# A change to a kernel

A Trainium2 kernel in raw Bass. Each change is traced through the code before it is run; then its result is given, and at the end why.

## The inputs

From the reference program:

~~~python
D_MODEL = 1024
BATCH = 1
SEQ = 256
DEPTH = 1
CHUNK = 64
EPS = 1e-6
RWKV_HEAD = 64
RWKV_HEADS = 8
RWKV_WIDTH = RWKV_HEADS * RWKV_HEAD
DECAY_LORA = 64
ICLR_LORA = 64
GATE_LORA = 128
GN_EPS = 64e-5
MLSTM_HEADS = 4
MLSTM_DK = 64
MLSTM_DV = 128
MLSTM_QK = MLSTM_HEADS * MLSTM_DK
MLSTM_WIDTH = MLSTM_HEADS * MLSTM_DV
CONV_WIDTH = 4
GATE_SOFTCAP = 15.0
MIX_WIDTH = RWKV_WIDTH + MLSTM_WIDTH
RWKV_COLS = 3 * RWKV_WIDTH + DECAY_LORA + ICLR_LORA + GATE_LORA
MLSTM_COLS = 2 * MLSTM_QK + 2 * MLSTM_WIDTH + 2 * MLSTM_HEADS
IN_COLS = RWKV_COLS + MLSTM_COLS
N_GROUPS = 4
EXPERTS_PER_GROUP = 8
N_EXPERTS = N_GROUPS * EXPERTS_PER_GROUP
TOP_K = 2
D_EXPERT = 256
DEPTH_2 = 2
N_EVEN = (DEPTH_2 + 1) // 2
N_ODD = DEPTH_2 // 2
GLA_HEADS = 4
GLA_DK = 64
GLA_DV = 128
GLA_RANK = 16
GLA_TAU = 16.0
GLA_CHUNK = 64
GLA_QK = GLA_HEADS * GLA_DK
GLA_V = GLA_HEADS * GLA_DV
SWA_HEADS = 8
SWA_KV_HEADS = 2
SWA_HEAD_DIM = 64
SWA_GROUP = SWA_HEADS // SWA_KV_HEADS
WINDOW = 128
def setup_inputs(seed=0):
    out = dict(first_inputs(seed))
    for name, value in second_inputs(seed + 1).items():
        if name != "x":
            out[name + "_2"] = value
    return out
def setup_inputs(seed=0):
    import zlib
    import numpy as np
    out = dict(_drawn_inputs(seed))
    spreads = {}
    factors = {'ada_b': 4.535,
     'mix_norm_w': 8.0,
     'rwkv_w_up': 25.304,
     'rwkv_k_k': 200.0,
     'rwkv_k_a': 4.478,
     'rwkv_gn_w': 64.0,
     'rwkv_gn_b': 200.0,
     'mlstm_conv_b': 200.0,
     'mlstm_i_b': 64.0,
     'mlstm_hn_w': 64.0,
     'ffn_norm_w': 34.528,
     'moe_b_group': 64.0,
     'moe_b_router': 64.0,
     'final_norm_w': 2.718,
     'gla_b_gate_2': 8.0,
     'gla_norm_w_2': 23.933,
     'attn_sinks_2': 200.0,
     'rwkv_w0': 8.0,
     'mlstm_conv_w': 8.0,
     'mlstm_f_b': 8.0,
     'ada_b_2': 2.956,
     'rel_bias_2': 20.594,
     'pool_scale_2': 5.947}
    for name, (base, spread) in spreads.items():
        noise = np.random.default_rng([zlib.crc32(name.encode()), seed]).standard_normal(out[name].shape)
        drawn = base * np.exp(spread * noise) if base else spread * noise
        out[name] = __import__('jax').numpy.asarray(drawn.astype(out[name].dtype))
    for name, factor in factors.items():
        out[name] = (out[name] * factor).astype(out[name].dtype)
    return out
~~~

## The kernel

This version passes the check below. Parts that the changes do not touch are left out, as marked.

~~~python
from contextlib import ExitStack
import concourse.bass as bass
from concourse import mybir
F32 = mybir.dt.float32
BF16 = mybir.dt.bfloat16
F32R = mybir.dt.float32r
I32 = mybir.dt.int32
ALU = mybir.AluOpType
ACT = mybir.ActivationFunctionType
AX_X = mybir.AxisListType.X
P = 128
D = 1024
SEQ = 256
TT = SEQ // P
KT = D // P
CH = 64
NC = SEQ // CH
EPS = 1e-6
GN_EPS = 64e-5
DECAY = 0.6065306597126334
RW_TILES = 14
IN_SLOTS = 13
NE = 32
FE = 256
SLOT = 2048
RING = 8
CAP = 15.0
NG, EG = 4, 8
# ... lines 29 to 38 stand in the diff
N_PIECES = 96
FF_SLOTS = 4
GLA_H, GLA_DV = 4, 128
SWA_H = 8
N_BUCKETS, MAX_DIST, WINDOW = 32, 128, 128
BIG = -1e30
STEP = {
    "c.ident": 7, "c.zeros": 16, "n.rstd0": 1, "n.rstd1": 2, "c.masks": 39, "m.rs": 1, "r.zero": 5, "r.rkp":
    7, "r.kh": 8, "r.kend": 9, "y.rs0": 1, "y.rs1": 2, "y.free": 4, "y.const": 15, "q.rstd0": 1, "q.rstd1": 2, "f.rstd0": 1,
    "bn.rstd0": 1, "f.rstd1": 2, "bn.rstd1": 2, "bp.zero": 3, "bp.len": 9, "bg.rs": 1, "bg.lo": 4, "l0.rstd0":
    1, "l0.rstd1": 2, "pn.rstd0": 1, "pn.rstd1": 2, "pp.zero": 3, "pp.g": 8, "l1.rstd0": 1, "l1.rstd1": 2,
    "z.rstd0": 1, "z.rstd1": 2, "c.sig": 1, "n.sq0": 1, "n.sq1": 2, "n.a": 6, "w.col7": 1, "w.col8": 2,
    "m.lf": 4, "w.col9": 3, "m.sig": 5, "w.col10": 4, "w.col11": 5, "m.exp": 7, "w.col12": 6, "w.col0": 7,
    "w.col1": 8, "w.col2": 9, "w.col3": 10, "w.col4": 11, "w.col5": 12, "w.col6": 13, "r.u": 2, "r.sqrt": 3,
    "r.sig": 11, "r.gtok": 12, "r.exp": 15, "r.pad": 19, "r.tok": 21, "i.a": 40, "o.hT0": 4, "o.hT1": 8,
    "q.sq0": 1, "q.sq1": 2, "q.a": 6, "e.lgt": 1, "e.expg": 2, "e.expd": 3, "f.sq0": 1, "bn.sq0": 1, "f.sq1": 2, "bn.sq1":
    2, "bn.a": 6, "bg.glr": 1, "bg.zb": 3, "bg.ln": 6, "bg.exp": 8, "bg.pad": 10, "bg.ket": 11, "bp.a": 13,
    "bs.hi0": 1, "bs.hi1": 2, "bs.exp0": 3, "bs.hi2": 6, "bs.exp1": 8, "bs.pt": 12, "bs.hi3": 13, "bo.hT": 4,
    "l0.sq0": 1, "l0.sq1": 2, "l0.a": 6, "pn.sq0": 1, "pn.sq1": 2, "pn.a": 6, "l1.sq0": 1, "l1.sq1": 2,
    "l1.a": 6, "z.sq0": 1, "z.sq1": 2, "n.ss0": 1, "n.ss1": 2, "n.xn0": 3, "n.xn1": 4, "n.mod": 7, "n.vh": 9,
    "n.v": 11, "w.prmc": 1, "w.gb": 2, "w.pre": 2, "m.conv": 16, "m.rows": 23, "m.z": 32, "m.pt": 38, "m.ss":
    48, "m.s": 50, "w.shift": 23, "r.sq": 2, "w.mod": 27, "r.kmod": 6, "r.scan": 10, "r.pend": 13, "r.bh": 14,
    "r.bend": 15, "r.q": 18, "r.bon": 19, "i.done": 56, "y.sub0": 3, "y.var0": 6, "y.done0": 9, "y.sub1": 12,
    "y.var1": 15, "y.done1": 18, "o.gate": 1, "o.x0": 5, "q.ss0": 1, "q.xn0": 2, "o.x1": 9, "q.ss1": 3,
    "q.xn1": 4, "q.mod": 4, "q.vh": 6, "q.v": 8, "e.lgt": 1, "e.g": 4, "e.d": 22, "e.cw": 31, "e.mk": 32, "e.pick": 52, "e.rk": 57, "f.mod": 2, "f.x0": 6,
    "f.ss0": 7, "f.n0": 8, "f.x1": 12, "bn.ss0": 1, "f.ss1": 13, "bn.xn0": 2, "f.n1": 14, "f.own1": 16, "bn.ss1": 3,
    "bn.xn1": 4, "bn.mod": 4, "bn.vh": 6, "bn.v": 8, "bg.scan": 4, "bg.kt": 6, "bg.kend": 8, "bg.at": 10,
    "bg.state": 22, "bg.ss": 26, "bg.y": 31, "bs.sub0": 6, "bs.sub1": 14, "bs.den": 18, "bs.y": 21, "bo.lo":
    4, "bo.len": 5, "bo.x0": 9, "l0.ss0": 1, "l0.xn0": 2, "bo.x1": 13, "l0.ss1": 3, "l0.xn1": 4, "l0.mod": 4,
    "l0.vh": 6, "l0.v": 8, "l0.x0": 12, "pn.ss0": 1, "pn.xn0": 2, "l0.x1": 16, "pn.ss1": 3, "pn.xn1": 4,
    "pn.mod": 6, "pn.vh": 8, "pn.v": 10, "pp.h": 10, "pp.x0": 15, "l1.ss0": 1, "l1.xn0": 2, "pp.x1": 19,
    "l1.ss1": 3, "l1.xn1": 4, "l1.mod": 4, "l1.vh": 6, "l1.v": 8, "l1.x0": 12, "z.ss0": 1, "z.out0": 2,
    "l1.x1": 16, "z.ss1": 3, "z.out1": 4, "n.t": 4, "w.prm": 1, "w.if": 2, "m.bc": 1, "m.sc0": 2, "m.sc1": 3,
    "m.num": 4, "r.n2": 1, "r.wa": 2, "r.vt": 3, "r.bonus": 4, "r.bt": 5, "r.kt": 6, "o.t": 8, "q.t": 4,
    "e.lgt": 1, "e.rt": 2, "e.rank": 3, "bn.t": 4, "bg.lr": 1, "bg.z": 2, "bg.at0": 3, "bg.tr": 5, "bg.ds": 6, "bg.o": 7, "bs.s0": 1,
    "bs.pt0": 7, "bs.o": 13, "l0.t": 4, "pn.t": 4, "pp.mm": 4, "l1.t": 4,
}
class Counter:
    def __init__(self, eng, sem, n=0):
        self.eng, self.sem, self.n = eng, sem, n
    def link(self, ins):
        self.n += 1
        ins.then_inc(self.sem, 1)
        self.eng.wait_ge(self.sem, self.n)
    def mark(self, ins):
        self.n += 1
        ins.then_inc(self.sem, 1)
    def at(self, name):
        assert STEP[name] == self.n, (name, self.n)
def program(nc, A, out):
    ctx = ExitStack()
    with ctx:
        def sb(name, shape, dt=F32):
            return ctx.enter_context(nc.sbuf_tensor(name, shape, dt))
        def sem(name):
            return ctx.enter_context(nc.semaphore(name))
        ps = ctx.enter_context(nc.psum_tensor("ps", [P, 8, 512], F32))
# ... lines 96 to 134 left out
        dtmp = sb("dtmp", [P, 512])
# ... lines 136 to 167 left out
        v = {s: sem("v_" + s) for s in "c n w m r i s p y o q e f bn bp bg bs bo l0 pn pp l1 z".split()}
        a = {s: sem("a_" + s) for s in "c n w m r i s o q e f bn bp bg bs bo l0 pn l1 z".split()}
        g = {s: sem("g_" + s) for s in "c n m r y q f bn bp bg l0 pn pp l1 z".split()}
        t = {s: sem("t_" + s) for s in "n w m r i o q e bn bg bs bo l0 pn pp l1".split()}
        ring_in = [sem(f"ring_in{i}") for i in range(RING)]
        x_in, c_in, prm_in, col_in, par_in, gate_in, row_in = (
            sem(n) for n in ("x_in", "c_in", "prm_in", "col_in", "par_in", "gate_in", "row_in"))
        v_ada = sem("v_ada")
        t_win = sem("t_win")
        s_out = sem("s_out")
        wout_in = sem("wout_in")
        t_ada, t_as, t_u, t_ds, t_y, t_out = (sem(n) for n in ("t_ada", "t_as", "t_u", "t_ds", "t_y", "t_out"))
# ... lines 180 to 233 left out
        zb, az, nb2, eb, enb, kend2 = (f2(kb) for kb in (40, 42, 44, 46, 48, 50))
        ket = area(52, 512).rearrange("p (a n) -> p a n", a=TT)
        at = area(54, 1024).rearrange("p (a h t) -> p a h t", a=TT, h=4)
        ktz = area(58, 1024).rearrange("p (h t) -> p h t", h=4)
        sg_state = area(64, 2048).rearrange("p (c i v) -> p c i v", c=4, i=2)
        qg, kg = f2(72), f2(74)
        gdec = area(76, 8).rearrange("p (i c) -> p i c", i=2)
        ggn = area(38, GLA_DV)
        gsq = area(78, 1024).rearrange("p (a n) -> p a n", a=TT)
        sc = area(40, 8 * 384).rearrange("p (h k) -> p h k", h=8)
        p_t = area(52, 24 * P).rearrange("p (j q) -> p j q", j=24)
        bias8 = area(83, 8 * 256).rearrange("p (h k) -> p h k", h=8)
        hots = arena[0:64, 30 * KB:30 * KB + 384]
        rel_sb = arena[0:64, 32 * KB:32 * KB + 8]
        ebc = arena[0:SWA_H, 34 * KB:34 * KB + 384]
        y2 = macc[:, 0:2, :]
        PAD = 16
        hp = area(0, 8 * 272).rearrange("p (k t) -> p k t", k=KT)
        hp_tok = hp[:, :, PAD:]
        pa = area(9, 8 * 272).rearrange("p (k t) -> p k t", k=KT)
        pb_ = area(40, 6 * 272).rearrange("p (k t) -> p k t", k=6)
        short = area(36.5, 64).rearrange("p (g t) -> p g t", g=4)
        pcnt, pcnti = area(56, 16), area(56.5, 16).bitcast(mybir.dt.int32)
        mod3_acc = [[wup[:, :, :].rearrange("p j n -> p (j n)"), gate2[:, 0, :], gate2[:, 2, :]],
                    [masks[:, :, :].rearrange("p i n -> p (i n)"), early[:, :], gate2[:, 3, :]]]
        mod1_slot = [macc[:, 0, :], macc[:, 1, :], gate1[:, 0, :], gate1[:, 1, :]]
        mod1_acc = [macc[:, 2, :], wup[:, :, :].rearrange("p j n -> p (j n)"), area(8, D)]
        mod3_slot = [dtmp[:, :], area(88, 512)]
        poolw = area(64, 2048).rearrange("p (g r n) -> p g r n", g=4, r=2)
        psc_b = area(72, 1024)
        frl = area(16, 1024).rearrange("p (a n) -> p a n", a=TT)
        fact, fact_hi, fact_lo = macc[:, 0, :], macc_r[:, 1, :], macc_r[:, 2, :]
        fact = fact.rearrange("p (a n) -> p a n", a=TT)
        fact_hi, fact_lo = (x.rearrange("p (a f n) -> p a f n", a=TT, f=4) for x in (fact_hi, fact_lo))
        mlp_hi = [area_r(kb, SLOT) for kb in (0, 8, 40, 48, 56, 64, 72, 80)]
        gT_hi = gate1_r[:, :, :].rearrange("p v n -> p (v n)").rearrange("p (k t) -> p k t", k=KT)
        nrm_b = wup[:, :, :].rearrange("p j n -> p (j n)")
        zeros_b = sb("zeros_b", [P, P], BF16)[:, :]
        moe_in = ring_in[0:6]
        over_in = [sem(f"over_in{i}") for i in range(3)]
        ada2_in = [sem(f"ada2_in{i}") for i in range(2)]
        rt_in, par2_in, bias_out, bias_in, nrm_in, pool_in = (
            sem(n) for n in ("rt_in", "par2_in", "bias_out", "bias_in", "nrm_in", "pool_in"))
        t_gather, t_gu, t_turn, t_dn, t_scatter, t_fin, a_hg, a_silu, a_y, v_sel, v_act, v_hg, v_turn, v_ye, v_ada2, v_fin = (
            sem(n) for n in ("t_gather", "t_gu", "t_turn", "t_dn", "t_scatter", "t_fin", "a_hg", "a_silu", "a_y", "v_sel", "v_act",
                             "v_hg", "v_turn", "v_ye", "v_ada2", "v_fin"))
        ring2 = [sem(f"ring2_{i}") for i in range(RING)]
# ... lines 281 to 288 stand in the diff
        scratch_d = nc.dram_tensor("bias_rows", (SWA_H, P * 384), F32, kind="Internal").ap()
        in2_cols = [0, 256, 512, 768, 1024, 1280, 1552, 1808, 2064]
        stream2 = [("in", c0) for c0 in in2_cols] + [("out", q) for q in range(4)]
        ones2 = arena[0:4, 86 * KB:87 * KB]
        def scratch(i):
            return ring[:, tmp_slot[i], :].rearrange("p (g h s) -> p g h s", g=4, h=4)
        iF, iA, iB, iC, iD, iQ = (scratch(i) for i in range(6))
        def chunk(x):
            return x.rearrange("p i (c s) -> p i c s", s=CH)
        def to_end():
            return pend[:, :, :].unsqueeze(3).to_broadcast([P, 4, NC, CH])
        def chunk2(x):
            return x.rearrange("p i (c s) -> p i c s", s=CH)
        def bank_of(step, gi):
            return (4 * step + gi) % 8
        def bank4(step, gi):
            return ps[:, bank_of(step, gi), :].rearrange("p (h s) -> p h s", h=4)
        INV_T = [
            ("F", None, None, None, None, None),
            ("G", bhz, 0, None, None, None),
            ("G", khz, 0, None, None, ("a", 0)),
            ("G", bhz, 1, None, None, ("v", 0)),
            ("G", khz, 1, None, None, ("v", 1)),
            ("V", iD, None, None, 1, ("v", 4)),
            ("M", iB, iA, None, 2, ("v", 5)),
            ("M", iA, iB, None, 2, ("v", 6)),
            ("M", iC, iQ, 1, 3, ("a", 1)),
            ("M", iD, iC, 2, None, ("a", 2)),
            ("M", iC, iD, None, None, ("v", 7)),
            ("M", iA, iQ, 3, 7, ("a", 3)),
            ("M", iB, iA, 4, None, ("a", 4)),
            ("M", iC, iQ, 5, 8, ("v", 8)),
            ("T", iQ, None, None, 9, ("a", 5)),
            ("M", iA, iQ, None, 10, ("v", 9)),
            ("M", iD, iB, 7, None, ("a", 6)),
            ("T", iQ, None, None, 11, ("a", 7)),
            ("M", iA, iQ, None, 12, ("v", 11)),
            ("M", iD, iB, 9, None, ("a", 8)),
        ]
        INV_A = [(i, s_, d_) for i, (s_, d_) in enumerate(
            [(0, iF), (6, iC), (7, iD), (9, iA), (10, iB), (12, iC), (14, iD), (15, iB), (17, iD), (18, iB)])]
        INV_V = [
            ("mask", 1, m_n16t, iB),
            ("mask", 2, m_ak, iD),
            ("maskF", None, m_n16, iA),
            ("ident", None, None, iQ),
            ("mask", 3, m_rb, grb),
# ... lines 336 to 374 left out
        def a_norm(act, st, shift, scale, after=None, between=None, meanwhile=None, out=hT, hi=None):
# ... lines 376 to 441 left out
        def window_sum(c, eng, dst, src, k0, k1, w):
            rows = lambda buf: buf[:, k0 - (2 if buf is pb_ else 0):k1 - (2 if buf is pb_ else 0)]
            c.link(eng.tensor_tensor(rows(dst)[:, :, PAD:], rows(src)[:, :, PAD:], rows(src)[:, :, PAD - w:PAD + SEQ - w], ALU.add))
# ... lines 445 to 457 left out
        def trailing(eng, lo, x, hi):
            return eng.tensor_tensor(lo, x, hi.bitcast(F32), ALU.subtract)
        def t_norm(pe, st, tiles=False, after=None):
# ... lines 461 to 463 left out
            for tt in range(TT):
                pe.wait_ge(v[st], STEP[f"{st}.xn{tt}"])
                for k in range(KT):
                    o = (k % 2) * 256 + tt * P
                    src = xn[:, tt, P * k:P * k + P] if tiles else xn[:, tt, k::8]
                    ins = nc.tensor.transpose(ps[:, k // 2, o:o + P], src, ident[:, :])
# ... lines 470 to 481 left out
        def main_in(sp, q, c):
            w, h = moe_rows(c)
            w = w[QE * q:QE * q + QE]
            src = (w.rearrange("e (p h t) n -> p e h (t n)", p=P, h=2) if c < 4 else w.rearrange("e (p h) n -> p e h n", h=2))
            sp.dma_start(moe_place(c), src[:, :, h, :]).then_inc(moe_in[c], 16)
# ... lines 487 to 494 left out
        def moe_landed(pe, i, c):
            kind, n = ITEMS[i]
            if kind == "main":
# ... lines 498 to 505 left out
        def ada2_chunk(sp, n):
            m, k = n // 12, n % 12
            vec, q = k // 4, k % 4
            if n >= 2:
                sp.wait_ge(v_ada2, 2 * n - 2)
# ... lines 511 to 513 left out
        def sp_moe(sp):
            sp.wait_ge(v["e"], STEP["e.rk"])
            for i in range(1, NI):
                kind, q = ITEMS[i]
                own = list(range(MOD0[i], MOD0[i + 1]))
                if kind == "over":
# ... lines 520 to 522 left out
                left = list(range(MOD0[i - 1], MOD0[i]))[2:] if ITEMS[i - 1][0] == "over" else []
# ... lines 524 to 577 left out
        def mod1_in(sp, n):
# ... lines 579 to 585 left out
            else:
                sp.wait_ge(v_ada2, ADA0 + n - 3)
            sp.dma_start(mod1_slot[n % 4], A["ada_w_2"][0, 1].rearrange("(p t) n -> p t n", t=8)
                         [:, k, vec * D:(vec + 1) * D]).then_inc(mod1_done[n % 4], 16)
        def sp_block2(sp):
            for i, (kind, c0) in enumerate(stream2):
                if i >= RING:
                    first = 2 if i == RING else 4 * (i - RING) + 4
                    for n in range(first, min(4 * (i - RING) + 8, 24)):
# ... lines 595 to 616 left out
            sp.wait_ge(t_fd, 16)
# ... lines 618 to 640 left out
        def sp_mlp(sp, layer):
            def chunk_in(m, j):
                sp.wait_ge(t_up, 16 * layer + 2 * (2 * m + j))
# ... lines 644 to 652 left out
        def _(sp):
# ... lines 654 to 656 left out
            for i, (kind, n) in enumerate(stream):
# ... lines 658 to 664 left out
                if kind == "ada":
                    vec, q = n // 4, n % 4
                    src = A["ada_w"][0].rearrange("(p t) n -> p t n", t=8)[:, 2 * q:2 * q + 2, vec * D:(vec + 1) * D]
                    sp.dma_start(dst.rearrange("p (t n) -> p t n", t=2), src).then_inc(ring_in[i % RING], 16)
                else:
                    src = A["w_in"][0].rearrange("(p t) n -> p t n", t=8)[:, :, 256 * n:256 * n + 256]
                    sp.dma_start(dst.rearrange("p (t n) -> p t n", t=8), src).then_inc(ring_in[i % RING], 16)
# ... lines 672 to 677 left out
        def mod3_piece(pool, n):
            m, vec, k, h = piece(n)
            if n >= 2:
                pool.wait_ge(v_ada2, ADA1 + n - 1)
# ... lines 682 to 684 left out
        def _(pool):
# ... lines 686 to 800 left out
            for i, (kind, o) in enumerate(ITEMS):
                if kind == "over":
# ... lines 803 to 815 left out
            c.at("bp.zero")
            c.link(nc.gpsimd.iota(pcnti, pattern=[[1, 16]], base=1, channel_multiplier=0))
            c.link(nc.gpsimd.tensor_copy(pcnt, pcnti))
            for gi in range(4):
                c.link(nc.gpsimd.tensor_scalar(short[:, gi, :], pcnt, float(2 ** (gi + 1)), 0.5 ** (gi + 1), ALU.min, ALU.mult))
            c.at("bp.len")
            c = Counter(pool, g["bg"])
            pool.wait_ge(v["bg"], STEP["bg.ss"])
            c.link(nc.gpsimd.tensor_tensor(small[:, 8:16], small[:, 8:16], nhalf[:, 0:8], ALU.pow))
            c.at("bg.rs")
            for q in range(3):
                pool.wait_ge(a["bs"], STEP[f"bs.hi{q}"])
                c.link(trailing(nc.gpsimd, ring_lo[:, (9 + q) % RING, :], ring[:, (9 + q) % RING, :], out_hi[q]))
            c.at("bg.lo")
            g_norm(pool, "l0")
            pool.wait_ge(v["bo"], STEP["bo.x1"])
            for n in range(N_PIECES):
                mod3_piece(pool, n)
            g_norm(pool, "pn")
            c = Counter(pool, g["pp"])
            for buf in (hp, pa, pb_):
                c.link(nc.gpsimd.memset(buf[:, :, 0:PAD], 0.0))
            c.at("pp.zero")
            pool.wait_ge(v["pn"], STEP["pn.v"])
            pool.wait_ge(a["pn"], STEP["pn.a"])
            window_sum(c, nc.gpsimd, pa, hp, 0, 2, 1)
            pool.wait_ge(v["bo"], STEP["bo.len"])
            lengthen(c, nc.gpsimd, 0, pa)
            window_sum(c, nc.gpsimd, pa, hp, 2, 4, 1)
            window_sum(c, nc.gpsimd, pb_, pa, 2, 4, 2)
            lengthen(c, nc.gpsimd, 1, pb_)
            c.at("pp.g")
            g_norm(pool, "l1")
            g_norm(pool, "z")
        mod_of = [(mod2[:, 0, 0:8], mod2[:, 0, 8:16]), (mod2[:, 1, 0:8], mod2[:, 1, 8:16]),
                  (mod2[:, 2, 16:24], mod2[:, 2, 24:32]), (mod2[:, 3, 0:8], mod2[:, 3, 8:16])]
        def a_mlp_loop(act, layer):
            def squares(m, j, tt, first=False):
                n = 16 * layer + 4 * m + 2 * j + tt + 1
                act.wait_ge(t_up, n)
                nc.scalar.activation(frl[:, tt, :], ps[:, 4 + tt, :], ACT.Relu).then_inc(a_fact, 1)
                act.wait_ge(a_fact, 2 * n - 1)
                if not first:
                    act.wait_ge(t_ft, n - 2)
                nc.scalar.activation(fact[:, tt, :], frl[:, tt, :], ACT.Square).then_inc(a_fact, 1)
            def chunk(m, j, first=False, last=False):
# ... lines 862 to 872 stand in the diff
                        w2_in(act, layer, m, j + 1, r)
            chunk(0, 0, first=True)
            with act.Fori(0, 3) as m:
# ... lines 876 to 881 stand in the diff
                act.wait_ge(mlp_in[s_], ring2_n[s_] + 64 * layer + 16 * (m + j // 2) + 16)
                nc.scalar.copy(mlp_hi[s_], ring[:, s_, :]).then_inc(a_w1, 1)
        def a_hT_hi(act, st, hi, half):
            act.wait_ge(v[st], STEP[st + (".vh", ".v")[half]])
            k = 4 * half
            nc.scalar.copy(hi[:, k:k + 4, :], hT[:, k:k + 4, :]).then_inc(a_hi, 1)
        def v_hT_lo(dve, st, hi, n):
            for i, k in enumerate((0, 4)):
                dve.wait_ge(a_hi, 2 * n + i + 1)
                trailing(nc.vector, hT_lo[:, k:k + 4, :], hT[:, k:k + 4, :], hi[:, k:k + 4, :]).then_inc(v_lo, 1)
        def v_w1_lo(dve, layer, m, j, parts=(0, 1)):
            for r in parts:
# ... lines 894 to 908 stand in the diff
                dve.wait_ge(a_w2, 16 * layer + 4 * m + 2 * j + r + 1)
                trailing(nc.vector, ring_lo[:, s_, :], ring[:, s_, :], mlp_hi[s_]).then_inc(v_w2, 1)
        def mod3_step(dve, n):
            m, vec, k, h = piece(n)
            acc = mod3_acc[m][vec][:, 512 * h:512 * h + 512]
            dve.wait_ge(mod3_in[n % 2], 16 * (n // 2 + 1))
            if n > 1:
                dve.wait_ge(v_ada2, ADA1 + n - 1)
            if k == 0 and vec < 2:
                ins = nc.vector.tensor_scalar(acc, mod3_slot[n % 2], ccol[:, 8 + k:9 + k], None, ALU.mult)
            else:
                ins = nc.vector.scalar_tensor_tensor(acc, mod3_slot[n % 2], ccol[:, 8 + k:9 + k], acc, ALU.mult, ALU.add)
            ins.then_inc(v_ada2, 1)
        def mod1_step(dve, n):
            vec, k = mod1_piece(n)
            acc, s_ = mod1_acc[vec], n % 4
            dve.wait_ge(mod1_done[s_], mod1_base[s_] + 16 * (n // 4 + 1))
            if k == 0:
                ins = nc.vector.tensor_scalar(acc, mod1_slot[s_], ccol[:, 8:9], None, ALU.mult)
            else:
                dve.wait_ge(v_ada2, ADA0 + n)
                ins = nc.vector.scalar_tensor_tensor(acc, mod1_slot[s_], ccol[:, 8 + k:9 + k], acc, ALU.mult, ALU.add)
            ins.then_inc(v_ada2, 1)
        def v_chunk(dve, layer, m, j, first=False, last=False, pieces=()):
            if not last:
                v_w1_lo(dve, layer, m, j + 1, (0,))
            if not first:
                v_squares_t(dve, layer, m, j - 1, 1)
            if not last:
                v_w1_lo(dve, layer, m, j + 1, (1,))
            for n in pieces[0:4]:
                mod3_step(dve, n)
            v_w2_lo(dve, layer, m, j)
            for n in pieces[4:8]:
                mod3_step(dve, n)
            v_squares_t(dve, layer, m, j, 0)
            for n in pieces[8:12]:
                mod3_step(dve, n)
        def v_mlp_loop(dve, layer):
            v_chunk(dve, layer, 0, 0, first=True)
            with dve.Fori(0, 3) as m:
                for j in (1, 2):
                    v_chunk(dve, layer, m, j)
            v_chunk(dve, layer, 3, 1, last=True)
            v_squares_t(dve, layer, 3, 1, 1)
        def v_mlp_mod3(dve):
            for ch in range(8):
                m, j = (0, 0) if ch == 0 else ((ch - 1) // 2, (ch - 1) % 2 + 1)
                v_chunk(dve, 0, m, j, first=ch == 0, last=ch == 7, pieces=range(12 * ch, 12 * ch + 12))
            v_squares_t(dve, 0, 3, 1, 1)
        def t_mlp_loop(pe, layer):
            def up(m, j, tt, first=False):
                s0 = 4 * (j % 2)
                if not first:
                    pe.wait_ge(a_fact, 32 * layer + 8 * m + 4 * j + 2 * tt - 2)
                for k in range(KT):
                    if first and tt == 0 and k % 4 == 0:
                        pe.wait_ge(v_lo, 2 * layer + 1 + k // 4)
                    if tt == 0 and k % 4 == 0:
                        pe.wait_ge(v_w1, 16 * layer + 4 * m + 2 * j + k // 4 + 1)
                    tok, cols = slice(P * tt, P * tt + P), slice(512 * (k % 4), 512 * (k % 4) + 512)
                    ins = mm3(ps[:, 4 + tt, :], gT_hi[:, k, tok], hT_lo[:, k, tok], mlp_hi[s0 + k // 4][:, cols],
                              ring_lo[:, s0 + k // 4, cols], start=k == 0, stop=k == KT - 1)
                ins.then_inc(t_up, 1)
# ... lines 973 to 985 stand in the diff
                    for h in range(2):
                        cols = slice(D * (f % 2) + 512 * h, D * (f % 2) + 512 * h + 512)
                        ins = mm3(ps[:, 2 * tt + h, :], fact_hi[:, tt, f, :], fact_lo[:, tt, f, :],
                                  mlp_hi[s0 + f // 2][:, cols], ring_lo[:, s0 + f // 2, cols])
                ins.then_inc(t_fd, 1)
            def chunk(m, j):
                up(m, j, 0)
                turn(m, j - 1, 1, first=isinstance(m, int) and m == 0 and j == 1)
                down(m, j - 1, 0)
                up(m, j, 1)
                turn(m, j, 0)
                down(m, j - 1, 1)
            up(0, 0, 0, first=True)
            pe.wait_ge(a[f"l{layer}"], STEP[f"l{layer}.a"])
            pe.wait_ge(v[f"l{layer}"], STEP[f"l{layer}.v"])
            t_zero(pe)
            up(0, 0, 1, first=True)
            turn(0, 0, 0, first=True)
            with pe.Fori(0, 3) as m:
                for j in (1, 2):
                    chunk(m, j)
            chunk(3, 1)
            turn(3, 1, 1)
            down(3, 1, 0)
            down(3, 1, 1)
        def t_zero(pe):
            for j in range(4):
                for q in range(4):
                    ins = nc.tensor.matmul(ps[:, j, P * q:P * q + P], zeros_b, zeros_b, start=True, stop=True,
                                           skip_group_check=True)
            return ins
        @block.scalar
        def _(act):
            c = Counter(act, a["c"])
            act.wait_ge(c_in, 32)
            c.link(nc.scalar.activation(csig[:, :], ccol[:, :], ACT.Sigmoid))
            c.at("c.sig")
            act.dma_start(adab_c[:, :, :], A["ada_b"].rearrange("o (v p t) -> p (o v) t", p=P, t=8)).then_inc(col_in, 16)
            act.dma_start(norm_c[:, 0, :], A["mix_norm_w"].rearrange("o (p t) -> p (o t)", t=8)).then_inc(col_in, 16)
            act.dma_start(norm_c[:, 1, :], A["ffn_norm_w"].rearrange("o (p t) -> p (o t)", t=8)).then_inc(col_in, 16)
            act.wait_ge(g["c"], STEP["c.zeros"])
            w_in_t = A["w_in"][0].rearrange("(p t) n -> p t n", t=8)
            act.dma_start(w_if[:, :, 0:4], w_in_t[:, :, 3328:3332]).then_inc(gate_in, 16)
            act.dma_start(w_if[:, :, 32:36], w_in_t[:, :, 3332:3336]).then_inc(gate_in, 16)
            act.dma_start(wup[0:64, 0, :], A["rwkv_w_up"][0]).then_inc(gate_in, 16)
            act.dma_start(wup[64:128, 1, :], A["rwkv_a_up"][0]).then_inc(gate_in, 16)
# ... lines 1032 to 1035 left out
            nc.scalar.copy(ebc, ps[0:SWA_H, 4, 0:384]).then_inc(a_bias, 1)
# ... lines 1037 to 1045 left out
            def columns(n):
# ... lines 1047 to 1049 left out
                if n < 7:
                    if n >= 2:
                        act.wait_ge(v["w"], STEP["w.pre"] + 3 * (n - 1))
                    c.link(nc.scalar.copy(raw[:, n % 2, :, 1:257], bank.rearrange("p (i t) -> p i t", i=2)))
                elif n < 9:
                    c.link(nc.scalar.copy(convraw[:, 2 * (n - 7):2 * (n - 7) + 2, 3:259],
                                          bank.rearrange("p (i t) -> p i t", i=2)))
                elif n < 11:
                    c.link(nc.scalar.copy(vm[:, :, 256 * (n - 9):256 * (n - 9) + 256],
# ... lines 1059 to 1102 left out
            c.link(nc.scalar.copy(gtok[:, :, :], ps[:, 4:6, :]))
            c.at("r.gtok")
            act.wait_ge(t["r"], STEP["r.vt"])
            c.link(nc.scalar.copy(vtok[:, :, :], ps[:, 0:2, :]))
# ... lines 1107 to 1111 left out
            c.link(nc.scalar.copy(khz[0:64, 0::2, :], kh[0:64, :, :]))
            c.link(nc.scalar.copy(khz[64:128, 1::2, :], kh[64:128, :, :]))
            act.wait_ge(v["r"], STEP["r.bh"])
            c.link(nc.scalar.copy(bhz[0:64, 0::2, :], bh[0:64, :, :]))
            c.link(nc.scalar.copy(bhz[64:128, 1::2, :], bh[64:128, :, :]))
            c.at("r.pad")
            act.wait_ge(t["r"], STEP["r.bt"])
            c.link(nc.scalar.copy(bend_t[:, :, :], ps[:, 4:6, :]))
            act.wait_ge(t["r"], STEP["r.kt"])
            c.link(nc.scalar.copy(kend_t[:, :, :], ps[:, 6:8, :]))
            c.at("r.tok")
            c = Counter(act, a["i"])
            for step, src, dst in INV_A:
                for gi in range(4):
                    act.wait_ge(t["i"], 4 * src + gi + 1)
                    c.link(nc.scalar.copy(dst[:, gi], bank4(src, gi)))
            c.at("i.a")
            c = Counter(act, a["s"])
            for ch in range(NC):
                r0 = CH * (ch % 2)
                act.wait_ge(t_u, ch + 1)
                c.link(nc.scalar.copy(ubuf[r0:r0 + CH, ch // 2, :], ps[r0:r0 + CH, 1, :]))
            c = Counter(act, a["o"])
            for tt in range(TT):
                tok = slice(P * tt, P * tt + P)
                for k in range(0, KT, 2):
                    act.wait_ge(t["o"], 4 * tt + k // 2 + 1)
                    c.link(nc.scalar.copy(hT[:, k:k + 2, tok], ps[:, k // 2, :].rearrange("p (k t) -> p k t", k=2)[:, :, tok]))
# ... lines 1140 to 1144 left out
            c.link(nc.scalar.copy(lg_t[0:36, :], ps[0:36, 7, 0:256]))
# ... lines 1146 to 1161 left out
            for i in range(NI):
# ... lines 1163 to 1172 left out
                nc.scalar.copy(y_e[:, 0:512], ps[:, 6, :]).then_inc(a_y, 1)
# ... lines 1174 to 1183 left out
            def copied(i):
                act.wait_ge(t_bin, i + 1)
                bank = bin_bank(i)
                if i < 2:
                    cp.link(nc.scalar.copy((qg, kg)[i][:, :, :], bank.rearrange("p (i t) -> p i t", i=2)))
                elif i < 4:
                    cp.link(nc.scalar.copy(vg[:, :, 256 * (i - 2):256 * (i - 2) + 256], bank.rearrange("p (a n) -> p a n", a=2)))
# ... lines 1191 to 1193 left out
                elif i < 8:
                    cp.link(nc.scalar.copy(sq_t[:, 2 * (i - 6):2 * (i - 6) + 2, :], bank.rearrange("p (i t) -> p i t", i=2)))
                else:
                    for kv in range(2):
                        for par in range(2):
                            cp.link(nc.scalar.copy(kz[64 * par:64 * par + 64, kv, par, :], bank[64 * kv:64 * kv + 64, 0:256]))
                    cp.link(nc.scalar.copy(svt[:, :, :], bank[:, 256:512].rearrange("p (a n) -> p a n", a=2)))
            c = Counter(act, a["bg"])
            act.wait_ge(t["bg"], STEP["bg.lr"])
            c.link(nc.scalar.copy(glr_t, ps[0:16, 0, 0:256]))
# ... lines 1204 to 1220 left out
            c.link(nc.scalar.copy(ktz[0:64, 0::2, :], kg[0:64, :, :]))
            c.link(nc.scalar.copy(ktz[64:128, 1::2, :], kg[64:128, :, :]))
# ... lines 1223 to 1225 left out
            c.link(nc.scalar.copy(ket[:, :, :], ps[:, 0, :].rearrange("p (a n) -> p a n", a=2)))
# ... lines 1227 to 1233 left out
            def out_hi_copy(q):
                act.wait_ge(ring2[(9 + q) % RING], 32)
                c.link(nc.scalar.copy(out_hi[q], ring[:, (9 + q) % RING, :]))
# ... lines 1237 to 1241 left out
            def weights_t(j):
                act.wait_ge(t["bs"], STEP["bs.pt0"] + j)
                c.link(nc.scalar.copy(p_t[:, 4 * j:4 * j + 4, :], ps[:, bs_bank[j], :].rearrange("p (j q) -> p j q", j=4)))
# ... lines 1245 to 1260 left out
            for k in range(0, KT, 2):
                act.wait_ge(t["bo"], k // 2 + 1)
                c.link(nc.scalar.copy(gT_hi[:, k:k + 2, :], ps[:, k // 2, :].rearrange("p (k t) -> p k t", k=2)))
# ... lines 1264 to 1279 left out
        def _(dve):
# ... lines 1281 to 1448 left out
            for step, (kind, src, arg, dst) in enumerate(INV_V):
                for gi in range(4):
                    if src is not None:
                        dve.wait_ge(t["i"], 4 * src + gi + 1)
                    if kind == "mask":
                        ins = nc.vector.tensor_tensor(dst[:, gi], bank4(src, gi), m4(arg), ALU.mult)
# ... lines 1455 to 1460 left out
                    elif kind == "lakv":
                        ins = nc.vector.tensor_copy(lakv[:, gi // 2, 256 * (gi % 2):256 * (gi % 2) + 256],
                                                    ps[:, bank_of(src, gi), 0:256])
                    else:
                        ins = nc.vector.tensor_tensor(dst[:, gi], dst[:, gi], bank4(src, gi), ALU.add)
# ... lines 1466 to 1584 left out
            chosen, slot_no, over, hit = (rx[:, 64 * i:64 * i + 64].rearrange("p (a e) -> p a e", a=TT) for i in range(4))
# ... lines 1586 to 1601 left out
            c.link(nc.vector.tensor_scalar(over, rank, float(CAPQ), None, ALU.is_gt))
            c.link(nc.vector.tensor_tensor(over, over, e2(block), ALU.mult))
            c.link(nc.vector.tensor_tensor(slot_no, rank, over, ALU.add))
            c.link(nc.vector.tensor_tensor(slot_no, slot_no, e2(k_e), ALU.add))
            c.link(nc.vector.tensor_tensor(slot_no, slot_no, chosen, ALU.mult))
            first = small[:, 4:6]
            second = small[:, 6:8]
            c.link(nc.vector.tensor_reduce(first, slot_no, AX_X, ALU.max))
            c.link(nc.vector.tensor_reduce(total, slot_no, AX_X, ALU.add))
            c.link(nc.vector.tensor_tensor(second, total, first, ALU.subtract))
            for i, at_ in enumerate((first, second)):
# ... lines 1613 to 1618 left out
            def selection(i):
                kind, q = ITEMS[i]
                q += QUADS if kind == "over" else 0
# ... lines 1622 to 1639 left out
            def modulation(n):
# ... lines 1641 to 1643 left out
                for r in range(2):
# ... lines 1645 to 1650 left out
                    ins.then_inc(v_ada2, 1)
                    dve.wait_ge(v_ada2, 2 * n + r + 1)
# ... lines 1653 to 1806 left out
            mx, es, dn = swm[:, 0:16], swm[:, 16:32], swm[:, 32:48]
            parts = ((0, sc[:, :, 0:P], P), (8, sc[:, :, P:3 * P], 2 * P))
            def under_maximum(o, s_, n):
                c.link(nc.vector.tensor_reduce(mx[:, o:o + 8], s_, AX_X, ALU.max))
                c.link(nc.vector.tensor_tensor(mx[:, o:o + 8], mx[:, o:o + 8], sink_b, ALU.max))
                c.link(nc.vector.tensor_tensor(es[:, o:o + 8], sink_b, mx[:, o:o + 8], ALU.subtract))
                c.link(nc.vector.tensor_tensor(s_, s_, mx[:, o:o + 8].unsqueeze(2).to_broadcast([P, 8, n]), ALU.subtract))
            dve.wait_ge(bias_in, 16)
            for j in range(6):
                dve.wait_ge(t["bs"], STEP["bs.s0"] + j)
                if j < 2:
                    c.link(nc.vector.scalar_tensor_tensor(sc[:, 4 * j:4 * j + 4, 0:P], ps[:, bs_bank[j], :].rearrange("p (h k) -> p h k", h=4),
                                                          0.125, bias8[:, 4 * j:4 * j + 4, P:2 * P], ALU.mult, ALU.add))
                    if j == 1:
                        under_maximum(*parts[0])
                        c.at("bs.sub0")
                else:
                    hs = slice(2 * (j - 2), 2 * (j - 2) + 2)
                    c.link(nc.vector.scalar_tensor_tensor(sc[:, hs, P:3 * P], ps[:, bs_bank[j], :].rearrange("p (h k) -> p h k", h=2),
                                                          0.125, bias8[:, hs, :], ALU.mult, ALU.add))
            under_maximum(*parts[1])
            c.at("bs.sub1")
            dve.wait_ge(a["bs"], STEP["bs.exp1"])
            for o, s_, n in parts:
                c.link(nc.vector.tensor_reduce(dn[:, o:o + 8], s_, AX_X, ALU.add))
            c.link(nc.vector.tensor_tensor(dn, dn, es, ALU.add))
            c.link(nc.vector.reciprocal(dn, dn))
            c.at("bs.den")
            dve.wait_ge(a["bs"], STEP["bs.hi3"])
            c.link(trailing(nc.vector, ring_lo[:, 12 % RING, :], ring[:, 12 % RING, :], out_hi[3]))
            for tt in range(TT):
                dve.wait_ge(t["bs"], STEP["bs.o"])
                c.link(nc.vector.tensor_tensor(y2[:, tt, 512:1024].rearrange("p (h n) -> p h n", h=8),
                                               ps[:, tt, :].rearrange("p (h n) -> p h n", h=8),
                                               dn[:, 8 * tt:8 * tt + 8].unsqueeze(2).to_broadcast([P, 8, 64]), ALU.mult))
            c.at("bs.y")
            c = Counter(dve, v["bo"])
            for k in range(0, KT, 2):
                dve.wait_ge(a["bo"], k // 2 + 1)
                c.link(trailing(nc.vector, hT_lo[:, k:k + 2, :], ps[:, k // 2, :].rearrange("p (k t) -> p k t", k=2),
                                gT_hi[:, k:k + 2, :]))
            c.at("bo.lo")
            dve.wait_ge(g["bp"], STEP["bp.len"])
            c.link(nc.vector.reciprocal(short[:, :, :], short[:, :, :]))
            c.at("bo.len")
            v_residual_norm(dve, c, "bo", gate2[:, 0, :], 4, lambda j: dve.wait_ge(t_bout, j + 1), "l0", *mod_of[1],
                            mod=lambda _: v_w1_lo(dve, 0, 0, 0, (0,)))
# ... lines 1854 to 1859 stand in the diff
            finished(8, 2, 1, 6)
            finished(9, 2, 2, 7)
            c = Counter(dve, v["pp"])
            dve.wait_ge(a["pn"], STEP["pn.a"])
            dve.wait_ge(g["pp"], STEP["pp.zero"])
            window_sum(c, nc.vector, pa, hp, 4, 8, 1)
            window_sum(c, nc.vector, pb_, pa, 4, 8, 2)
            window_sum(c, nc.vector, pa, pb_, 4, 8, 4)
            window_sum(c, nc.vector, pb_, pa, 6, 8, 8)
            lengthen(c, nc.vector, 2, pa)
            mean_less_input(c, 2, pa)
            lengthen(c, nc.vector, 3, pb_)
            mean_less_input(c, 3, pb_)
            dve.wait_ge(g["pp"], STEP["pp.g"])
            mean_less_input(c, 0, pa)
            mean_less_input(c, 1, pb_)
            c.at("pp.h")
            finished(10, 3, 0, 0)
            finished(11, 3, 1, 1)
            finished(12, 3, 2, 2)
            dve.wait_ge(v_fin, 12)
            cf = Counter(dve, v["f"], STEP["f.own1"])
            mod_own(cf, 3)
            dve.wait_ge(pool_in, 32)
            c.link(nc.vector.tensor_tensor(gate2[:, 2, :], gate2[:, 2, :], psc_b, ALU.mult))
            v_residual_norm(dve, c, "pp", gate2[:, 2, :], 4, lambda j: dve.wait_ge(t["pp"], j + 1), "l1", *mod_of[3],
                            mod=lambda _: v_w1_lo(dve, 1, 0, 0, (0,)))
            v_hT_lo(dve, "l1", gT_hi, 1)
            v_w1_lo(dve, 1, 0, 0, (1,))
            v_mlp_loop(dve, 1)
            c = Counter(dve, v["l1"], STEP["l1.v"])
            cz = Counter(dve, v["z"])
            dve.wait_ge(nrm_in, 32)
            for tt in range(TT):
                v_residual(dve, c, "l1", gate2[:, 3, :], 0, tt, lambda j: dve.wait_ge(t_fd, 31 + j // 2))
                v_mean(dve, cz, "z", tt)
                dve.wait_ge(g["z"], STEP[f"z.rstd{tt}"])
                cz.link(nc.vector.scalar_tensor_tensor(x_sb[:, tt, :], x_sb[:, tt, :], small[:, tt:tt + 1], gate2[:, 0, :],
                                                       ALU.mult, ALU.mult))
                cz.at(f"z.out{tt}")
        @block.tensor
        def _(pe):
            pe.wait_ge(hot_in, 32)
            nc.tensor.matmul(ps[0:SWA_H, 4, 0:384], rel_sb[0:33, :], hots[0:33, :], start=True, stop=True).then_inc(t_bias, 1)
            pe.wait_ge(g["c"], STEP["c.ident"])
            pe.wait_ge(v_ada, 8)
            t_columns(macc[:, 0, :], ps[:, 6, :]).then_inc(t_ada, 1)
# ... lines 1907 to 2006 left out
            def to_tokens(src, bank, name):
                for tt in range(TT):
                    for i in range(4):
                        ins = nc.tensor.transpose(ps[:, bank + tt, P * i:P * i + P], src[:, i, P * tt:P * tt + P], ident[:, :])
# ... lines 2011 to 2230 left out
            for i in range(NI):
                m = MOD_DONE.get(i)
                gate_up(i, 0)
                if m is not None:
                    pe.wait_ge(v_turn, i)
                    pe.wait_ge(v_ada2, ADA0)
# ... lines 2237 to 2296 left out
            pe.wait_ge(v_ada2, ADA0 + 8)
# ... lines 2298 to 2340 left out
            pe.wait_ge(v_ada2, ADA1)
# ... lines 2342 to 2396 left out
            pe.wait_ge(v_ada2, ADA1 + 48)
# ... lines 2398 to 2402 left out
            pe.wait_ge(v_ada2, ADA2)
# ... lines 2404 to 2438 left out
def kernel(**inputs):
# ... lines 2440 to 2445 left out
    for name in _INS + ["hots"]:
        a = distance_buckets() if name == "hots" else _np.ascontiguousarray(inputs[name])
        arrays[f"in_{name}_dram"] = a
        A[name] = nc.dram_tensor(f"in_{name}_dram", a.shape, _mybir.dt.from_np(a.dtype), kind="ExternalInput").ap()
# ... lines 2450 to 2453 left out
~~~

## The check

Each version is built for the chip and then run in the instruction-level simulator with its race detector on. The run must end, and the outputs must be finite and agree with the reference within bounds. A version can fail by a data race, a semaphore race, a deadlock, NaN or inf, wrong values, a read of memory that it has not written, or a refusal by the build. The simulator fills memory that was never written with NaN and refuses most reads of bytes that still belong to an earlier tile.

## Change 1, to the kernel above

~~~diff
--- before.py
+++ after.py
@@ -29,10 +29,10 @@
 QE = 4
 QUADS = NE // QE
 CAPQ = P // QE
-ITEMS = [("main", 0), ("over", 0), ("main", 1), ("main", 2), ("over", 1), ("main", 3), ("main", 4), ("over", 2),
-         ("main", 5), ("main", 6), ("over", 3), ("main", 7)]
+ITEMS = [("main", 0), ("main", 1), ("over", 0), ("main", 2), ("main", 3), ("over", 1),
+         ("main", 4), ("main", 5), ("over", 2), ("main", 6), ("main", 7), ("over", 3)]
 NI = len(ITEMS)
-N_MODS = [0, 4, 0, 0, 4, 0, 0, 4, 0, 0, 0, 0]
+N_MODS = [0, 0, 4, 0, 0, 4, 0, 0, 4, 0, 0, 0]
 MOD0 = [sum(N_MODS[:i]) for i in range(NI + 1)]
 MOD_DONE = {MOD0.index(12): 0}
 ADA0, ADA1, ADA2 = 24, 48, 144
@@ -281,8 +281,8 @@
         t_bin, t_bout, hot_in = (sem(n) for n in ("t_bin", "t_bout", "hot_in"))
         mlp_in = ring2
         ring2_n = [16 * len(range(i, 13, RING)) for i in range(RING)]
-        t_up, t_ft, t_fd, a_fact, v_fact_t, a_w1, v_w1, a_w2, v_w2 = (
-            sem(n) for n in ("t_up", "t_ft", "t_fd", "a_fact", "v_fact_t", "a_w1", "v_w1", "a_w2", "v_w2"))
+        t_up, t_ft, t_fd, a_fact, a_ft, v_fact_t, a_w1, v_w1, a_w2, v_w2 = (
+            sem(n) for n in ("t_up", "t_ft", "t_fd", "a_fact", "a_ft", "v_fact_t", "a_w1", "v_w1", "a_w2", "v_w2"))
         t_bias, a_bias, a_hi, v_lo = (
             sem(n) for n in ("t_bias", "a_bias", "a_hi", "v_lo"))
         mod3_in = [sem(f"mod3_in{i}") for i in range(2)]
@@ -862,11 +862,14 @@
                 if not last:
                     a_w1_hi(act, layer, m, j + 1)
                 squares(m, j, 0, first)
+                if not first:
+                    a_squares_t(act, layer, m, j - 1, 1)
                 for r in range(2):
                     s_ = 4 * (j % 2) + 2 + r
                     act.wait_ge(mlp_in[s_], ring2_n[s_] + 64 * layer + 16 * (m + j // 2) + 16)
                     nc.scalar.copy(mlp_hi[s_], ring[:, s_, :]).then_inc(a_w2, 1)
                 squares(m, j, 1, first)
+                a_squares_t(act, layer, m, j, 0)
                 if not first and not last:
                     act.wait_ge(t_fd, 16 * layer + 2 * (2 * m + j))
                     for r in range(2):
@@ -876,6 +879,7 @@
                 for j in (1, 2):
                     chunk(m, j)
             chunk(3, 1, last=True)
+            a_squares_t(act, layer, 3, 1, 1)
         def a_w1_hi(act, layer, m, j, parts=(0, 1)):
             for r in parts:
                 s_ = 4 * (j % 2) + r
@@ -894,15 +898,13 @@
                 s_ = 4 * (j % 2) + r
                 dve.wait_ge(a_w1, 16 * layer + 4 * m + 2 * j + r + 1)
                 trailing(nc.vector, ring_lo[:, s_, :], ring[:, s_, :], mlp_hi[s_]).then_inc(v_w1, 1)
+        def a_squares_t(act, layer, m, j, tt):
+            act.wait_ge(t_ft, 16 * layer + 4 * m + 2 * j + tt + 1)
+            nc.scalar.copy(fact_hi[:, tt], ps[:, 6 + tt, :].rearrange("p (f n) -> p f n", f=4)).then_inc(a_ft, 1)
         def v_squares_t(dve, layer, m, j, tt):
-            n = 16 * layer + 4 * m + 2 * j + tt + 1
-            dve.wait_ge(t_ft, n)
-            if not (isinstance(m, int) and m == 0 and j == 0):
-                dve.wait_ge(t_fd, n - 2)
-            src = ps[:, 6 + tt, :].rearrange("p (f n) -> p f n", f=4)
-            nc.vector.tensor_copy(fact_hi[:, tt], src).then_inc(v_fact_t, 1)
-            dve.wait_ge(v_fact_t, 2 * n - 1)
-            trailing(nc.vector, fact_lo[:, tt], src, fact_hi[:, tt]).then_inc(v_fact_t, 1)
+            dve.wait_ge(a_ft, 16 * layer + 4 * m + 2 * j + tt + 1)
+            trailing(nc.vector, fact_lo[:, tt], ps[:, 6 + tt, :].rearrange("p (f n) -> p f n", f=4),
+                     fact_hi[:, tt]).then_inc(v_fact_t, 1)
         def v_w2_lo(dve, layer, m, j):
             for r in range(2):
                 s_ = 4 * (j % 2) + 2 + r
@@ -973,13 +975,13 @@
             def turn(m, j, tt, first=False):
                 pe.wait_ge(a_fact, 32 * layer + 8 * m + 4 * j + 2 * tt + 2)
                 if not first:
-                    pe.wait_ge(v_fact_t, 32 * layer + 8 * m + 4 * j + 2 * tt - 2)
+                    pe.wait_ge(v_fact_t, 16 * layer + 4 * m + 2 * j + tt - 1)
                 for f in range(4):
                     ins = nc.tensor.transpose(ps[:, 6 + tt, P * f:P * f + P], fact[:, tt, f::4], ident[:, :])
                 ins.then_inc(t_ft, 1)
             def down(m, j, tt):
                 s0 = 4 * (j % 2) + 2
-                pe.wait_ge(v_fact_t, 32 * layer + 8 * m + 4 * j + 2 * tt + 2)
+                pe.wait_ge(v_fact_t, 16 * layer + 4 * m + 2 * j + tt + 1)
                 for f in range(4):
                     if tt == 0 and f % 2 == 0:
                         pe.wait_ge(v_w2, 16 * layer + 4 * m + 2 * j + f // 2 + 1)
@@ -1854,6 +1856,7 @@
             v_hT_lo(dve, "l0", gT_hi, 0)
             v_w1_lo(dve, 0, 0, 0, (1,))
             v_mlp_mod3(dve)
+            dve.wait_ge(v_ada2, ADA2)
             c = Counter(dve, v["l0"], STEP["l0.v"])
             v_residual_norm(dve, c, "l0", gate2[:, 1, :], 0, lambda j: dve.wait_ge(t_fd, 15 + j // 2), "pn", *mod_of[2],
                             mod=mods_of_pool, out=hp_tok)
~~~

### Trace

**1. The hunks, in order.**
- `ITEMS`/`N_MODS`: the "over" items move from positions 1, 4, 7, 10 to 2, 5, 8, 11, and the four-chunk groups move from 1, 4, 7 to 2, 5, 8. `MOD0` and `MOD_DONE` follow.
- Semaphores: `a_ft` is added.
- ACT `chunk`: two `a_squares_t` calls. They read PSUM banks 6 and 7 and write `fact_hi` (`macc_r[:, 1, :]`).
- ACT loop tail: `a_squares_t(act, layer, 3, 1, 1)`.
- `v_squares_t`: loses its copy and its `t_ft`, `t_fd` and `v_fact_t` waits. It now increments `v_fact_t` once instead of twice.
- PE `turn`/`down`: thresholds on `v_fact_t` are halved.
- DVE: `dve.wait_ge(v_ada2, ADA2)` is added after `v_mlp_mod3`.

**2. Item tables.** The new `MOD0` is 0,0,0,4,4,4,8,8,8,12,12,12,12, so `MOD_DONE = {9: 0}`; before it was 8. Old: the last group belonged to item 7, with PE waiting in item 8. New: the group belongs to item 8, with PE waiting in item 9 on `v_turn >= 9` and `v_ada2 >= 24`. Twelve chunks with two increments each make 24. Both tables shift by one together.

**3. SP order.** For item 3, `left` takes `range(0, 4)[2:]`, since item 2 is "over"; items 6 and 9 do likewise. The last "over", item 11, has no successor, but its group `range(12, 12)` is empty, so nothing is lost. Both tables keep 8 mains and 4 overs, so per-kind totals hold. Could hidden code index the item after the last, or assume that the last item is "main"? Lines 520 to 522, 524 to 577, 803 to 815 and 1163 to 1172 are left out, so this stays open and gives no printed fault.

**4. Numbering of the turned squares.** With n = 16·layer + 4m + 2j + tt + 1, ACT issues (0,0,0) as n=1 in its first chunk. At m=0, j=1 it issues (0,0,1) as n=2, then (0,1,0) as n=3. At m=2, j=2 it issues (2,1,1) as n=12, then (2,2,0) as n=13. The last chunk gives 14 and 15, and the tail call gives 8+4+2+1+1 = 16. Each adds one to `a_ft`, 16 per layer, so layer 1 starts at 17. DVE issues its sixteen `v_squares_t` in the same order in both `v_mlp_mod3` and `v_mlp_loop`. One engine increments `a_ft` and one increments `v_fact_t`, so no wait has two sources.

**5. PE thresholds.** `down` waits for `16 * layer + 4 * m + 2 * j + tt + 1`, which is n. `turn` waits for `... + tt - 1`, which is n-2, the last use of that bank. In the loop at m=0, `turn(0,0,1)` is not marked first and waits for 0, as the old form did. In layer 1 that turn waits for 16, which layer 0 fully supplies. Counts agree.

**6. Does losing `dve.wait_ge(t_fd, n - 2)` expose `fact_hi` or `fact_lo` to the earlier `down`?** PE order in a chunk is `up(j,0)`, `turn(j-1,1)`, `down(j-1,0)`, `up(j,1)`, `turn(j,0)`, `down(j-1,1)`. So `turn(j,0)` follows `down(j-1,0)`. `turn(j,1)`, in the next chunk, follows `down(j-1,1)`. The Trainium skill's TensorE page states that matmuls start and end in program order, and that a transpose is a matmul. Thus `t_ft >= n` implies that the down of n-2 has finished reading. ACT waits for exactly that before writing `fact_hi`; DVE inherits it through `a_ft` before writing `fact_lo`. The dropped wait was implied.

**7. Can ACT overwrite `fact_hi[:, tt]` while DVE's subtraction for n-2 reads it?** Turn n waited for `v_fact_t >= n-2`, and ACT waits on turn n, so this is ordered. For the first turn of layer 1 no such wait stands, but the preceding `down(3,1,0)` on PE waited for `v_fact_t` 15, covering half 0.

**8. PSUM banks 6 and 7.** The order is PE write, `t_ft`, ACT read, `a_ft`, DVE read, `v_fact_t`, PE write n+2. ACT and DVE never share the bank, which matters because the Trainium skill's PSUM page says that even two reads collide. While DVE reads bank 6, ACT may be on bank 4 or 7, and PE elsewhere.

**9. First ACT write into `macc[:, 1, :]`.** These bytes previously held `y2` and, earlier, a `mod1_slot`. The turn behind `t_ft` 1 comes after PE's "bo" transposes, whose results ACT itself awaits through `t["bo"]`. No stale reader of `y2` remains.

**10. Deadlock on the longer ACT queue?** In chunk j, `a_squares_t(j-1,1)` needs `turn(j-1,1)`, behind `up(j,0)`. That turn needs `squares(j-1,1)` from ACT's previous chunk and DVE's (j-2,1). Both are earlier. `squares(j,1)` needs `up(j,1)`, behind `down(j-1,0)`, which needs `v_fact_t` (j-1,0) and `v_w2` of j-1, both from DVE's previous chunk. `a_squares_t(j,0)` needs `turn(j,0)`, behind those only. The later `t_fd` wait needs `down(j-1,1)`, fed by DVE's (j-1,1). DVE reaches that after `v_w1_lo(j+1, 0)`, whose ACT copy heads the same ACT chunk. In chunk 0, `turn(0,0,0)` sits behind `up(0,0,1)`, for which ACT already waited. The last chunk ends with n=16 after `turn(3,1,1)`. No cycle appears.

**11. Waits that went with the DVE block.** Its self-wait on `2 * n - 1` ordered a copy that no longer exists there. That self-wait had also drained earlier DVE work, the final modulation steps included. `dve.wait_ge(v_ada2, ADA2)` now covers their accumulators: 24 + 24 + 96 = 144 is reached exactly by `mod3_step` 95. Within the steps, n waits for `ADA1 + n - 1`, its own unchanged guard. Weight slots remain chained through `mlp_in`, `a_w1` and `a_w2`.

**12. Legality.** `nc.scalar.copy` reads fp32 PSUM, and both operands are [P, 4, 128]; ACT already writes rounded halves such as `mlp_hi` this way. DVE's subtraction has one PSUM input and one SBUF input. One semaphore is added.

**13. Weighing.** No printed line gives a fault. The riskiest new access is ACT's write of `fact_hi`, closed by `act.wait_ge(t_ft, ...)` together with PE order and the `v_fact_t` wait in `turn`. The residual risk is an "over" item now ending the expert list, whose buffer handling lies in omitted lines. The forecast is a pass.

Verdict before the run: it passes the check (chance of passing: 73 in 100).

### Result

The version passed the check. It also gave the right result on a Trainium2 chip.

## Why change 1 passed

A near version failed with a data race:

~~~text
RaceCondition: Single-core race (core 0)
WRITE(dtmp) without proper synchronization with prior op READ(dtmp) which is DVE instruction #731, but this WRITE is only synchronized with DVE instructions through #730.
[cut]
~~~

From that version to this one:

~~~diff
--- before.py
+++ after.py
@@ -1857,4 +1857,5 @@
             v_w1_lo(dve, 0, 0, 0, (1,))
             v_mlp_mod3(dve)
+            dve.wait_ge(v_ada2, ADA2)
             c = Counter(dve, v["l0"], STEP["l0.v"])
             v_residual_norm(dve, c, "l0", gate2[:, 1, :], 0, lambda j: dve.wait_ge(t_fd, 15 + j // 2), "pn", *mod_of[2],
~~~

The place most likely to break is the end of `v_mlp_mod3`. `mod3_slot[0]` is `dtmp`, so each even `mod3_step` reads `dtmp`. Step 95 waits for `ADA1 + n - 1` = 48 + 94 = 142, which covers steps 0 to 93. Step 94, the last reader of `dtmp`, is left without a wait.

Before the change, the last `v_squares_t` closed this by accident. Its `dve.wait_ge(v_fact_t, 2 * n - 1)`, with n = 16, waited for 31, the increment of a copy issued after step 95. The change moves that copy to ACT and drops the self-wait.

The first residual wait, `t_fd` at 15, cannot replace it. It follows `v_fact_t` 15, issued before steps 92 to 95. The near version therefore reports a `dtmp` write ordered only "through #730" against a read at #731. Likely #730 is step 93, #731 is step 94, and the writer is in `v_residual_norm`, whose body is left out.

`dve.wait_ge(v_ada2, ADA2)` asks for 144 = 24 + 24 + 96, so all 96 steps must finish first. The deciding rule, that issue order on DVE is not enough without a wait or an explicit drain, is read from the message, which does not name the writer's engine, with the writer taken to be on DVE; the VectorE page says it for read-after-write only. The near version on a chip: not run.

The trace in hindsight. The forecast was right. Step 11 decided it: it saw that the removed self-wait "had also drained earlier DVE work" and that 144 is reached at step 95. 

Step 11 is incomplete: it says the new wait covers "their accumulators", while the message names the slot `dtmp`, read last by step 94. Step 13 then ranked the `fact_hi` write as riskiest and left `dtmp` unnamed.

Step 3 rested on left-out lines and said so; step 9 leaned partly on left-out code. The pass and the correct chip result answer both doubts for the runs made.

To carry over. When a block holding a same-engine self-wait moves to another engine, list every earlier access that wait covered, reads of reused scratch such as `dtmp` included, and find the wait that covers the last of them before the next write.
